# A change to a kernel

A Trainium2 kernel in raw Bass. Each change is traced through the code before it is run; then its result is given, and at the end why.

## The inputs

From the reference program:

~~~python
D_MODEL = 1024
BATCH = 1
SEQ = 512
DEPTH = 2
DEC_BATCH = 8
DEC_SEQ = 1
PAST_LEN = 1024
PAGE_SIZE = 128
N_HEADS = 16
HEAD_DIM = 64
KV_HEADS_A = 4
KV_HEADS_B = 2
G_A = N_HEADS // KV_HEADS_A
G_B = N_HEADS // KV_HEADS_B
IDX_HEADS = 8
IDX_DIM = 64
TOPK_MAX = 256
WINDOW = 128
Q_BLOCK = 128
N_BUCKETS = 32
MAX_DISTANCE = 128
D_FF = 4 * D_MODEL
ALPHA = (2 * DEPTH) ** 0.25
BETA = (8 * DEPTH) ** -0.25
N_A_LAYERS = (DEPTH + 1) // 2
N_B_LAYERS = DEPTH // 2
LN_EPS = 1e-5
NEG = -1e30
ATTN_SCALE = HEAD_DIM ** -0.5
IDX_SCALE = IDX_HEADS ** -0.5 * IDX_DIM ** -0.5
A_SIZES = [N_HEADS * HEAD_DIM, KV_HEADS_A * HEAD_DIM, KV_HEADS_A * HEAD_DIM, IDX_HEADS * IDX_DIM, IDX_DIM, IDX_HEADS]
A_IN = sum(A_SIZES)
A_SPLIT_POINTS = [int(c) for c in np.cumsum(A_SIZES)[:-1]]
B_SIZES = [N_HEADS * HEAD_DIM, KV_HEADS_B * HEAD_DIM, KV_HEADS_B * HEAD_DIM]
B_IN = sum(B_SIZES)
B_SPLIT_POINTS = [int(c) for c in np.cumsum(B_SIZES)[:-1]]
~~~

The reference program's inputs, by name, type and shape:

~~~text
x_prompt: float32 [1, 512, 1024]
x_sample: float32 [8, 1, 1024]
cache_k: float32 [1, 80, 128, 4, 64]
cache_v: float32 [1, 80, 128, 4, 64]
cache_idx_k: float32 [1, 80, 128, 64]
state_win_k: float32 [1, 8, 128, 2, 64]
state_win_v: float32 [1, 8, 128, 2, 64]
page_table: int32 [8, 8]
rel_bias_table: float32 [32, 16]
a_w_in: float32 [1, 1024, 2120]
a_w_out: float32 [1, 1024, 1024]
a_idx_ln_g: float32 [1, 64]
a_idx_ln_b: float32 [1, 64]
b_w_in: float32 [1, 1024, 1280]
b_w_out: float32 [1, 1024, 1024]
b_sink: float32 [1, 16]
ln1_g: float32 [2, 1024]
ln1_b: float32 [2, 1024]
ln2_g: float32 [2, 1024]
ln2_b: float32 [2, 1024]
mlp_w1: float32 [2, 1024, 4096]
mlp_w2: float32 [2, 4096, 1024]
~~~

## The kernel

This version passes the check below. Parts that the changes do not touch are left out, as marked.

~~~python
from contextlib import ExitStack
import math
import numpy as np
import concourse.bass as bass
from concourse import mybir
F32 = mybir.dt.float32
F32R = mybir.dt.float32r
I32 = mybir.dt.int32
ALU = mybir.AluOpType
ACT = mybir.ActivationFunctionType
AXX = mybir.AxisListType.X
P = 128
D = 1024
KT = D // P
SEQ, DB = 512, 8
TOK = SEQ + DB
TG = TOK // 2
NH, HD = 16, 64
PAST, PAGE = 1024, 128
NPG = PAST // PAGE
POOL_PAGES = 80
IDXH = 8
TOPK_P, TOPK_S = 128, 256
NB_, MAXD = 32, 128
ALPHA = (2 * 2) ** 0.25
NEG = -1e30
TAKEN = -3.0e38
EPS = 1e-5
QSCALE = HD ** -0.5
ISCALE = IDXH ** -0.5 * HD ** -0.5
QT = SEQ // P
NATW = HD + IDXH + 256
PAIRS = NH // 2
A_IN, A_OUT, MLP0, B_IN, B_OUT, MLP1, U_END = 0, 14, 22, 86, 96, 104, 168
CHUNKS = 4
SKEW = 768
POOL_LO = (8, 16)
LO_SKIP = POOL_LO[1] - POOL_LO[0]
LO_PIECES = 4
# ... lines 40 to 46 stand in the diff
STEP = (128.0 / 2048, 8.0 / 2048, 1.0 / 2048)
SLOT_OF = (2, 3, 4, 5, 6, 7, 8, 9, 12, 13, 14)
IDX_SP = 2
FIRST_TILES = {11: (0, 1, 8), 12: (1, 2, 8), 13: (2, 4, 8), 14: (4, 5, 12), 15: (5, 6, 12)}
LAST_SLOTS, FIRST_SLOTS = (2, 3, 0, 1), (4, 5, 2, 3)
STATIC_UNITS = 14
def even_on_dve(n, g, q):
    return n < 3 and (g == 0 or q == 0)
def evens(n, g, q):
    return 5 * n + 4 * g + (q + 1 if g == 0 else 1)
SEVEN = CHUNKS - 1
A11, A12, S4, A22, S3, S1, S2 = range(7)
BANK = {A12: 0, S4: 1, A22: 2, S3: 3, S1: 4, S2: 5, A11: 6}
HOME = (4, 0, 5, 1, 6, 2, 7, 3)
class Sevens:
# ... lines 62 to 76 left out
def kv_pages(n):
    if n == 12:
        return (4, NPG), (4, 4), (0, 4)
    a, b = KV_SPLIT[n]
    return (0, a), (a, b), (b, NPG)
# ... lines 82 to 94 left out
class Turns:
    def __init__(self, blocks, n0, pb, ptb, out_hi, out_lo, by_pair=False):
        self.steps = []
        if by_pair:
            self.steps = [(t, p, 2) + blocks(t) for p in range(0, PAIRS, 2) for t in range(QT)]
        else:
            for t in range(QT):
# ... lines 102 to 124 left out
def constants():
# ... lines 126 to 132 left out
    for b in range(DB):
        c[b, C_WD + 8 * b:C_WD + 8 * b + 8] = 1.0
        c[NH * b:NH * b + NH, C_SAM + b] = 1.0
        c[NH * b + 1:NH * b + NH, C_BLK + NH * b:C_BLK + NH * b + NH] = 1.0
# ... lines 137 to 139 left out
def digit_steps():
    h = np.tile(np.arange(NH, dtype=np.uint64), DB)
# ... lines 142 to 151 left out
def program(nc, io):
    with ExitStack() as ctx:
# ... lines 154 to 156 left out
        def place(name, shape, dt=F32, at=None):
            n = int(np.prod(shape[1:]))
            if at is None:
                at = words[0]
                words[0] += (n + 7) // 8 * 8
            off = (base + 31) // 32 * 32 + 4 * at
            assert off + 4 * n <= usable, (name, off + 4 * n, usable)
            return nc.alloc_sbuf_tensor_at(name, shape, dt, offset=off)
        def sem(name):
            return ctx.enter_context(nc.semaphore(name))
        UQ = place("UQ", [P, 14, TOK])
        YA = place("YA", [P, KT, TOK], at=6 * TOK)
        SEQS = place("SEQS", [16, 640], at=12 * TOK)
        X32 = place("X32", [P, KT, TOK])
        KVX = place("KVX", [P, 2, NPG, 256], at=14 * TOK)
        xw = words[0]
        XH = place("XH", [P, KT, TOK], F32R)
        XL = place("XL", [P, KT, TOK], F32R)
        KVR = [place(f"KVR{n}", [P, NPG, 256], at=xw + n * KT // 2 * TOK) for n in range(4)]
        BT = place("BT", [P, NH, 512], at=xw + 16640)
        KVB = place("KVB", [P, 4, NPG, 256], at=xw + 16640)
# ... lines 178 to 187 left out
        KVI = place("KVI", [P, 2, NPG, 256], at=hw)
        BT0 = place("BT0", [P, NH, P], at=0)
# ... lines 190 to 194 left out
        words[0] = xw + 16640 + NH * 512
        KVW = place("KVW", [P, 2, NPG, 256], at=words[0])
# ... lines 197 to 201 left out
        PTD = place("PTD", [P, NPG, P], at=rw)
        WRAW = place("WRAW", [P, 3, KT, P], at=words[0])
        words[0] += 2 * KT * P
        NAT = place("NAT", [P, 5, NATW])
        kw = words[0]
        KID = place("KID", [P, 5, 2, HD])
        KVZ = place("KVZ", [P, NPG, 256], at=kw)
# ... lines 209 to 213 left out
        SC = place("SC", [P, 3, 512], at=ww)
        MK12 = place("MK12", [P, 640], F32R, at=ww + 1536)
        MK3 = place("MK3", [P, 512], F32R, at=hw + 7600)
        RS = place("RS", [P, 2, 512], at=ww + 1536)
        VW = place("VW", [P, DB, P], at=ww)
        QBB = place("QBB", [P, DB * 144], at=ww + 1024)
        PTDB = place("PTDB", [P, P], at=ww + 2176)
        PDW = place("PDW", [P, P], at=ww + 2304)
        PBC = place("PBC", [P, 1024], at=kw)
        PTBB = place("PTBB", [P, 1024], at=kw + 1024)
        PTBC = place("PTBC", [P, 1024], at=rw)
        MP = place("MP", [P, TOK], at=ww + 1024)
        SQQ = place("SQQ", [P, 2, TG], at=ww + 1024)
        SQS = place("SQS", [P, TOK], at=ww + 1544)
        SQA = place("SQA", [P, TOK], at=ww + 2064)
# ... lines 229 to 234 stand in the diff
        HHX = place("HHX", [P, 3, 4, TG], F32R, at=0)
        HLX = place("HLX", [P, 3, 4, TG], F32R, at=14 * TOK)
        SUM1 = place("SUM1", [P, 4, TG], at=20 * TOK)
        SRAW = place("SRAW", [P, 2, 4, P], at=kw)
        SUM56 = place("SUM56", [P, 4, 2, TG], at=kw + 1024)
        HRAW = place("HRAW", [P, 3, TG], at=kw + 1024 + 2080)
        TRAW = place("TRAW", [P, 3, TG], at=kw + 1024 + 2080 + 784)
        CST = place("CST", [P, C_END])
        IDR = place("IDR", [P, P], F32R)
        CH = place("CH", [NB_, H_END - 640])
        CHS = place("CHS", [NB_, 640], at=11 * TOK - 120)
        TAB = place("TAB", [NB_, 16])
        TREP = place("TREP", [NB_, P])
        LNP = place("LNP", [P, 4, 2, KT])
        IGB = place("IGB", [P, 2, HD])
        SNK = place("SNK", [P, NH])
# ... lines 251 to 281 left out
        PS = ctx.enter_context(nc.psum_tensor("PS", [P, 8, 512], F32))
        PSF = PS[:].rearrange("p a b -> p (a b)")
        bskew = nc.dram_tensor("bias_skewed", [P, NH, SKEW], F32, kind="Internal").ap()
# ... lines 285 to 295 left out
        x_back = sem("x_back")
        mask_done, dg_done = sem("mask_done"), sem("dg_done")
        toe_out, toe_skew = sem("toe_out"), sem("toe_skew")
        toe_in = [sem(f"toe_in{t}") for t in range(QT)]
        win_in, vwin_in = sem("win_in"), sem("vwin_in")
        outs = sem("outs")
        hi_done = sem("hi_done")
        lo_pool, lo_dve = sem("lo_pool"), sem("lo_dve")
        unit_done = sem("unit_done")
        ev_act, ev_dve = sem("ev_act"), sem("ev_dve")
        relu_done = sem("relu_done")
        hh_done, hl_done = sem("hh_done"), sem("hl_done")
        x_hi, x_lo = sem("x_hi"), sem("x_lo")
        nat_mm, nat_ev = sem("nat_mm"), sem("nat_ev")
        kstat, ksd, kid = sem("kstat"), sem("ksd"), sem("kid")
# ... lines 311 to 316 stand in the diff
        r_ind, r_dig, ord_in = sem("r_ind"), sem("r_dig"), sem("ord_in")
        wd_ready, wb_ev = sem("wd_ready"), sem("wb_ev")
        top_p = sem("top_p")
        qb_ready = sem("qb_ready")
        x_used, bt_copy = sem("x_used"), sem("bt_copy")
        kv_used = sem("kv_used")
        dl_mm, d_mx, d_exp, d_p = sem("dl_mm"), sem("d_mx"), sem("d_exp"), sem("d_p")
        dt_mm, dt_ev, do_mm, do_hi, do_lo = (sem("dt_mm"), sem("dt_ev"), sem("do_mm"),
                                             sem("do_hi"), sem("do_lo"))
        qk_mm, smx, pexp, pnorm = sem("qk_mm"), sem("smx"), sem("pexp"), sem("pnorm")
        pt_mm, pt_ev, idr_ready = sem("pt_mm"), sem("pt_ev"), sem("idr_ready")
        ov_ev = sem("ov_ev")
        o_mm, o_hi, o_lo = sem("o_mm"), sem("o_hi"), sem("o_lo")
        mp_mm, mp_ev, d0_done, pre_done = (sem("mp_mm"), sem("mp_ev"), sem("d0_done"),
                                           sem("pre_done"))
# ... lines 332 to 345 left out
        def wait_product(eng, sv, p, block):
            if block in (A12, A22):
                eng.wait_ge(unit_done, sv.unit(p, block) + 1)
            else:
                eng.wait_ge(prod, sv.products(p, block))
# ... lines 351 to 355 left out
        def page_number(eng, n, pg):
            b = K_ORDER[n] if n < DB else n - DB
            return eng.value_load(PT[0:1, bass.ds(pg + b * NPG, 1)],
                                  min_val=0, max_val=POOL_PAGES - 1)
        def fetch_page(eng, n, pg, page):
            pl = KV_PLACE[n]
            done = kv_sp if eng is nc.sync else kv_pool if eng is nc.gpsimd else kv_act
            cache = io["cacheK"] if n < DB else io["cacheV"]
            dst = kv_place(n)[:, bass.ds(pg, 1), :]
            eng.dma_start(dst.rearrange("p o n -> p (o n)"),
                          cache[bass.ds(page, 1), :, :].rearrange("o p n -> (o p) n")
                          ).then_inc(done[pl], 16)
        def load_page(eng, n, pg):
            fetch_page(eng, n, pg, page_number(eng, n, pg))
        def load_index_page(eng, half, c, pg, done):
            page = eng.value_load(PT[0:1, bass.ds(c * 16 + (8 * half + pg), 1)],
                                  min_val=0, max_val=POOL_PAGES - 1)
            eng.dma_start(IK[HD * half:HD * half + HD, bass.ds(c, 1), pg * P:(pg + 1) * P],
                          io["cacheI"][bass.ds(page, 1), :, :].rearrange("o d k -> d o k")
                          ).then_inc(done, 16)
        def page_numbers(eng, q, samples):
            return {n: [page_number(eng, n, pg) for pg in range(*kv_pages(n)[q])]
                    for n in samples}
        def load_sample(eng, q, n, numbers):
            for pg, page in zip(range(*kv_pages(n)[q]), numbers[n]):
                fetch_page(eng, n, pg, page)
        def load_first_values(eng, q, numbers):
            eng.wait_ge(x_used, 1)
            for n in V_HALF:
                load_sample(eng, q, n, numbers)
        def load_values(eng, q, numbers):
            eng.wait_ge(unit_done, A_OUT)
            for n in V_LATE:
                if kv_before(n):
                    eng.wait_ge(kv_used, kv_before(n))
                load_sample(eng, q, n, numbers)
        masks = (MK0[:], MK12[:, 0:256], MK12[:, 256:640], MK3[:])
        turns_a = Turns(lambda t: (0, t + 1), 0, [PB[:, n] for n in range(3)],
                        [PTB[:, n] for n in range(2)], XH, XL)
        turns_b = Turns(lambda t: (max(t - 1, 0), t + 1), turns_a.N, (PBB[:, 0], PBB[:, 1], PBC[:]),
                        (PTBB[:], PTBC[:]), HH, HL, by_pair=True)
        def quad_banks(j):
            return PS[:, j:j + 5:4, 0:TG]
        TB, HSB = TF[:].bitcast(I32), HSF[:].bitcast(I32)
        block = ctx.enter_context(nc.Block())
        @block.sync
        def _(sp):
            def load_unit(u, slot):
                sp.dma_start(WRAW[:, slot, :, :].rearrange("p k m -> p (k m)"),
                             io["wall"][bass.ds(u, 1), :, :].rearrange("o p n -> (o p) n")
# ... lines 406 to 419 left out
            with sp.Fori(4 - IDX_SP, 4) as c:
                for pg in range(NPG):
                    load_index_page(sp, 1, c, pg, idx_sp)
            sp.wait_ge(seq_ev, 1)
            sp.dma_start(bseq, SEQS[:]).then_inc(toe_out, 16)
# ... lines 425 to 427 left out
            def early(i, s):
                sp.wait_ge(lo_dve, i * 2 + (s - 1))
                load_unit(i * 2 + s, s)
                for n in ((4, 5), (0, 1))[s]:
                    for q in range(2):
                        load_page(sp, n, i * 2 + (q - 2))
            with sp.Fori(1, POOL_LO[0] // 2) as i:
# ... lines 435 to 437 left out
            sp.wait_ge(toe_out, 16)
            for i0 in range(0, P, 32):
                sp.dma_start(bass.AP(tensor=bskew.tensor, offset=i0 * (NH * SKEW + 1),
                                     ap=[[NH * SKEW + 1, 32], [SKEW, NH], [1, 640]]),
                             bass.AP(tensor=bseq.tensor, offset=0,
                                     ap=[[0, 32], [640, NH], [1, 640]])).then_inc(toe_skew, 16)
            early(POOL_LO[0] // 2, 1)
            sp.wait_ge(toe_skew, 16 * 4)
            sp.wait_ge(is_relu, 3 * IDXH)
# ... lines 447 to 465 left out
            sp.dma_start(io["vp"], NAT[:, 0:QT, HD + IDXH:NATW]).then_inc(outs, 16)
            sp.dma_start(io["vs"], NAT[0:DB, 4, HD + IDXH:NATW]).then_inc(outs, 16)
# ... lines 468 to 473 left out
            with sp.Fori(POOL_LO[1] // 2 + 1, B_IN // 2 + 4) as i:
# ... lines 475 to 481 left out
            sp.dma_start(io["wv"], NAT[:, QT - 1, 0:P]).then_inc(outs, 16)
            later_units(B_IN // 2 + 4)
            for b in range(DB):
                sp.dma_start(VW[P - 1:P, b, :], NAT[b:b + 1, 4, 0:P]).then_inc(vwin_in, 16)
# ... lines 486 to 492 left out
            with sp.Fori(B_OUT // 2 + 2, U_END // 2) as i:
# ... lines 494 to 497 left out
                    k, c = slice(2 * q, 2 * q + 2), slice(TG * g, TG * g + TG)
                    sp.dma_start(io["yT"][:, k, c], X32[:, k, c]).then_inc(outs, 16)
            sp.wait_ge(outs, 16 * (9 + 8))
        @block.gpsimd
        def _(pool):
            nc.gpsimd.memset(NAT[:, 4, :], 0.0).then_inc(z_nat, 1)
            nc.gpsimd.memset(QB[:], 0.0).then_inc(z_qb, 1)
            pool.wait_ge(pt_in, 16)
            for half in range(2):
                for c in range(4 - half * IDX_SP):
                    for pg in range(NPG):
                        load_index_page(pool, half, c, pg, idx_in)
            def low_part(u, slot):
                pool.wait_ge(hi_done, u + 1)
                for q in range(LO_PIECES):
                    k = slice(q * KT // LO_PIECES, (q + 1) * KT // LO_PIECES)
# ... lines 514 to 522 stand in the diff
            for pg in range(4):
                load_page(pool, 3, pg)
            for u in range(POOL_LO[0], A_OUT):
                low_part(u, u % 2)
                if u < POOL_LO[0] + 4:
                    load_page(pool, 3, 4 + u - POOL_LO[0])
            load_first_values(pool, 1, numbers)
            load_values(pool, 1, numbers)
            for u in range(A_OUT, POOL_LO[1]):
                low_part(u, u % 2)
            pool.wait_ge(bt_back, 16)
            for h in range(NH):
                nc.gpsimd.tensor_tensor(BT[:, h, 256:512], BT[:, h, 256:512],
                                        CST[:, C_WIN:C_WIN + 2 * P], ALU.add
                                        ).then_inc(bwin, 1)
        @block.tensor
        def _(pe):
# ... lines 540 to 643 left out
            def mlp(n, base, ev_base):
# ... lines 645 to 650 left out
                def first_half(c, i0):
                    if c < SEVEN:
                        if i0 < 3:
                            with pe.Fori(i0, 3) as i:
                                two(c * 16 + i * 2)
                        two(c * 16 + 6, apart=True)
                    else:
                        with pe.Fori(i0, 4) as i:
# ... lines 659 to 812 left out
            for k in range(KT):
                if k % 2 == 0:
                    pe.wait_ge(x_in[k // 2], 32)
                for t in range(5):
                    m = P if t < QT else DB
# ... lines 818 to 827 left out
            items = [(t, h) for t in range(1, QT) for h in range(IDXH)]
            spans = ((0, 512), (512, 1024), (1024, 1025))
            def index_scores(n0, n1):
                for n in range(n0, n1):
                    t, h = items[n]
                    if n >= 4:
                        pe.wait_ge(is_relu, n - 3)
# ... lines 835 to 838 left out
            def sample_scores():
                pe.wait_ge(is_relu, len(items))
# ... lines 841 to 848 left out
            def sample_sums():
                for n, (c0, c1) in enumerate(spans):
# ... lines 851 to 860 left out
            for u in range(STATIC_UNITS):
                if u == 2:
                    pe.wait_ge(kid, 1)
                    for t in range(QT):
# ... lines 865 to 918 left out
            def sample_out(b):
                return PS[32 * (b % 4):32 * (b % 4) + NH, 6 + b // 4, 0:256]
            def sample_values():
                pe.wait_ge(d_p, 1)
                for k in range(NPG):
# ... lines 924 to 929 left out
                for b in range(DB):
                    pe.matmul(sample_out(b), PNEW[:, NH * b:NH * b + NH],
                              NAT[0:DB, 4, HD + IDXH:NATW], start=True, stop=False)
                pe.wait_ge(dt_ev, 2)
                for quad in (range(0, 4), range(4, 8)):
                    for b in quad:
                        wait_kv(DB + b)
                    for k in range(NPG):
                        for b in quad:
                            mm = pe.matmul(sample_out(b), PTD[:, k, NH * b:NH * b + NH],
                                           kv_place(DB + b)[:, k, :], start=False,
                                           stop=(k == NPG - 1))
                            if k == NPG - 1:
# ... lines 943 to 957 left out
            prompt_attention(turns_a, lambda p: 4 + p // 4,
                             lambda kb, p, e: NAT[:, kb, 72 + HD * (2 * (p // 4) + e):
# ... lines 960 to 965 left out
            def turn_values():
                for t in range(QT):
# ... lines 968 to 990 left out
            def sample_b(i):
# ... lines 992 to 1002 left out
                if i == 13:
                    pe.wait_ge(dt_ev, 3)
                    pe.wait_ge(vwin_in, 16 * DB)
                    for b in range(DB):
                        mm = pe.matmul(PS[:, 1, P + b * NH:P + (b + 1) * NH], VW[:, b, :],
                                       PTDB[:, b * NH:(b + 1) * NH], start=True, stop=True)
# ... lines 1009 to 1025 left out
            prompt_attention(turns_b, lambda p: 4,
                             lambda kb, p, e: NAT[:, kb, HD * e:HD * e + HD], sample_b,
# ... lines 1028 to 1032 left out
        def _(act):
# ... lines 1034 to 1041 left out
            def mlp(n, base, ev_base, nxt):
# ... lines 1043 to 1046 left out
                def rectify(c, m, amid=None, after_high=None):
# ... lines 1048 to 1054 left out
                    nc.scalar.activation(RL[:].rearrange("p (g t) -> p g t", g=2),
                                         src, ACT.Relu).then_inc(relu_done, 1)
# ... lines 1057 to 1075 left out
                def start_sums(g, *ks):
# ... lines 1077 to 1079 left out
                    for k in ks:
                        nc.scalar.activation(YA[:, k:k + 2, c], X32[:, k:k + 2, c], ACT.Copy,
                                             scale=float(ALPHA)).then_inc(ya_init, 1)
# ... lines 1083 to 1113 left out
                def first_tiles():
                    pair = 4 * SEVEN * layer
                    def relu(m):
# ... lines 1117 to 1119 left out
                        nc.scalar.activation(RL[:].rearrange("p (g t) -> p g t", g=2),
                                             quad_banks(m), ACT.Relu).then_inc(relu_done, 1)
# ... lines 1122 to 1175 left out
            def last_units(n, b, ev, nxt):
# ... lines 1177 to 1204 left out
                def odd(g, q):
                    c = slice(TG * g, TG * g + TG)
                    act.wait_ge(scaled, 8 * n + 4 * g + q + 1)
                    for k in range(2 * q + even_on_dve(n, g, q), 2 * q + 2):
                        ins = nc.scalar.activation(X32[:, k, c], YA[:, k, c], ACT.Identity,
                                                   scale=LNP[:, n, 0, k:k + 1],
# ... lines 1211 to 1226 left out
                nc.scalar.activation(MP[:].rearrange("p (g t) -> p g t", g=2), PS[:, 4:6, 0:TG],
                                     ACT.Copy, scale=float(KT)).then_inc(mp_ev, 1)
# ... lines 1229 to 1285 left out
            def prompt_attention(tn, sink, between=None, evict=None, split=None):
                n0 = tn.n0
                def exps(i):
                    t, p, pairs, lo, hi = tn.steps[i]
                    act.wait_ge(smx, n0 + i + 1)
                    for j, (e, g, at) in enumerate(tn.heads_at(i)):
# ... lines 1292 to 1314 left out
                def normalise_second(i):
# ... lines 1316 to 1321 left out
                    nc.scalar.activation(x, x, ACT.Copy, scale=SM[:, i % 3, 1:2]
# ... lines 1323 to 1346 left out
                act.wait_ge(x_in[q], 32)
                k = slice(2 * q, 2 * q + 2)
                ins = nc.scalar.activation(XH[:, k, :], X32[:, k, :], ACT.Copy)
            ins.then_inc(x_hi, 1)
            high_part(0, 0)
            high_part(1, 1)
            act.wait_ge(z_nat, 1)
            for t in range(5):
                m = P if t < QT else DB
                act.wait_ge(nat_mm, t + 1)
                nc.scalar.activation(NAT[0:m, t, :], PS[0:m, t, 0:NATW], ACT.Copy
                                     ).then_inc(nat_ev, 1)
            act.wait_ge(seq_mm, 1)
            nc.scalar.activation(SEQS[:], PSF[0:16, 3072:3072 + 640], ACT.Copy
                                 ).then_inc(seq_ev, 1)
# ... lines 1362 to 1377 stand in the diff
                        nc.scalar.activation(SR[:, c0:c1], PSF[0:HD, 2048 + c0:2048 + c1],
                                             ACT.Relu).then_inc(ds_relu, 1)
                    act.wait_ge(ds_sum, 1)
# ... lines 1381 to 1391 stand in the diff
                else:
                    nc.scalar.activation(UQ[:, u, :].rearrange("p (g t) -> p g t", g=2),
                                         banks(u % 2), ACT.Copy, scale=QSCALE
                                         ).then_inc(ev_act, 1)
                if u == 2:
                    act.wait_ge(kit_mm, 1)
                    nc.scalar.activation(KIT[:, 0:512], PS[:, 4, :], ACT.Copy
                                         ).then_inc(kit_ev, 1)
                    nc.scalar.activation(KIT[:, 512:520], PS[:, 5, 0:DB], ACT.Copy
                                         ).then_inc(kit_ev, 1)
                    nc.scalar.activation(
                        WB[:].rearrange("p (b h) -> p b h", b=DB),
                        PS[0:HD, 6, 0:DB].rearrange("p (b o) -> p b o", o=1).broadcast_to(
                            [HD, DB, NH]), ACT.Copy).then_inc(wb_ev, 1)
                if u == 3:
                    act.wait_ge(kid, 1)
                    act.dma_start(io["kip"], KID[:, 0:QT, 0, :]).then_inc(outs, 16)
                    act.dma_start(io["kis"], KID[0:DB, 4, 0, :]).then_inc(outs, 16)
                if u == 8:
                    act.wait_ge(outs, 16 * 2)
                    act.wait_ge(ikn_ready, 1)
                    with act.Fori(0, 4) as pg:
                        load_page(act, 12, pg)
# ... lines 1415 to 1420 stand in the diff
                c0, c1 = 384 - P * t, 512 - P * t
                act.dma_start(BT[:, :, c0:c1], bskew[:, :, 127 + c0:127 + c1]
                              ).then_inc(toe_in[t], 16)
            act.wait_ge(kv_used, DB)
            act.wait_ge(toe_in[0], 16)
            nc.scalar.activation(BT[:, :, 384:512], BT0[:], ACT.Copy).then_inc(bt_copy, 1)
            act.wait_ge(d_mx, 1)
            nc.scalar.activation(PD[:], PD[:], ACT.Exp, bias=DST[:, 1:2],
                                 accum_out=DST[:, 2:3]).then_inc(d_exp, 1)
            act.wait_ge(dt_mm, 1)
            nc.scalar.activation(PNEW[:], PS[0:DB, 6, 0:P], ACT.Copy).then_inc(dt_ev, 1)
            nc.scalar.activation(PTD[:].rearrange("p k r -> p (k r)"), PSF[:, 2048:2048 + 1024],
                                 ACT.Copy).then_inc(dt_ev, 1)
            act.wait_ge(toe_skew, 16 * 4)
            load_bias(1)
# ... lines 1436 to 1462 left out
            for j in range(4):
                act.wait_ge(unit_done, B_IN + j + 1)
                nc.scalar.activation(UQ[:, 4 + j, :].rearrange("p (g t) -> p g t", g=2),
                                     quad_banks(j), ACT.Copy,
                                     scale=QSCALE if j >= 2 else 1.0).then_inc(ev_act, 1)
            act.wait_ge(vt_mm, 1)
            for t in range(QT):
                nc.scalar.activation(NAT[:, t, 0:P], PS[:, 4, t * P:(t + 1) * P], ACT.Copy
                                     ).then_inc(vt_ev, 1)
            nc.scalar.activation(NAT[0:DB, 4, 0:P], PS[0:DB, 5, 0:P], ACT.Copy).then_inc(vt_ev, 1)
            def query_evict(j):
                if j % 2 and j < 12:
                    l = 4 + j // 2
                    act.wait_ge(unit_done, B_IN + l + 1)
                    nc.scalar.activation(UQ[:, 4 + l, :].rearrange("p (g t) -> p g t", g=2),
                                         banks(0), ACT.Copy, scale=QSCALE).then_inc(ev_act, 1)
# ... lines 1479 to 1502 left out
        def _(dve):
# ... lines 1504 to 1509 left out
            def low_part(u, slot):
                if isinstance(u, int):
                    dve.wait_ge(hi_done, u + 1)
                V.tensor_tensor(WLO[:, slot], WRAW[:, slot], WHI[:, slot].bitcast(F32),
                                ALU.subtract).then_inc(lo_dve, 1)
            def banks(slot):
                return PS[:, 2 * slot:2 * slot + 2, 0:TG]
            def mlp(n, base, ev_base, nxt):
# ... lines 1518 to 1520 left out
                def square(c, m, out):
# ... lines 1522 to 1525 left out
                    V.tensor_tensor(out, RL[:].rearrange("p (g t) -> p g t", g=2),
                                    src, ALU.mult).then_inc(ev_dve, 1)
# ... lines 1528 to 1533 left out
                def next_low(c, m):
                    if m < 5 and not (c == 0 and m < 4) or c == SEVEN:
                        low_part(base + 16 * c + m + 2, m % 2)
# ... lines 1537 to 1576 left out
                def first_tiles():
                    pair = 4 * SEVEN * layer
                    raw = HRAW[:, 0:3:2, :]
                    def square_of(m, out):
                        dve.wait_ge(relu_done, sq0 + m + 1)
                        V.tensor_tensor(out, RL[:].rearrange("p (g t) -> p g t", g=2),
                                        quad_banks(m), ALU.mult).then_inc(ev_dve, 1)
# ... lines 1584 to 1605 left out
                def weight_sum(sv, p, block):
# ... lines 1607 to 1616 left out
                    elif block == S1:
                        dve.wait_ge(s_sum, 3 * q + 1)
                        V.tensor_tensor(SRAW[:].rearrange("p s k m -> p s (k m)"),
                                        WRAW[:, 1:3, 0:4].rearrange("p s k m -> p s (k m)"),
                                        a22.rearrange("p (o k) m -> p o (k m)", o=1).broadcast_to(
                                            [P, 2, 4 * P]), ALU.add).then_inc(s_sum, 1)
# ... lines 1623 to 1641 left out
                def take(sv, p, block):
# ... lines 1643 to 1646 left out
                    if block in (A12, A22):
                        to = YA[:, 2 * p + (block == A22), :].rearrange("p (g t) -> p g t", g=2)
                    else:
                        to = SUM1[:, p:p + 1, :] if block == A11 else SUM56[:, p]
                    if sv.c == 0 and block in (A11, S1):
                        ins = V.tensor_copy(to, src)
                    else:
                        ins = V.tensor_tensor(to, to, src, ALU.add)
                    ins.then_inc(ev_dve if block in (A12, A22) else acc, 1)
                for c in range(SEVEN):
# ... lines 1657 to 1685 left out
                    for p in range(4):
# ... lines 1687 to 1695 left out
                        else:
# ... lines 1697 to 1701 left out
                            else:
                                low_part(first, 0)
# ... lines 1704 to 1706 left out
                            else:
                                low_part(first + 1, 1)
# ... lines 1709 to 1717 left out
                for m in range(8):
# ... lines 1719 to 1726 left out
                    if m < len(steps):
                        if m:
                            dve.wait_ge(comb, 7 * layer + m)
                        to, more = steps[m]
                        V.tensor_tensor(to, to, more, ALU.add).then_inc(comb, 1)
# ... lines 1732 to 1734 left out
            def last_units(n, b, ev, residual, nxt):
# ... lines 1736 to 1742 left out
                def shift(k0, k1):
                    y = YA[:, k0:k1, :]
                    mp = MP[:].rearrange("p (o t) -> p o t", o=1).broadcast_to([P, k1 - k0, TOK])
                    if residual:
                        ins = V.scalar_tensor_tensor(out=y, in0=X32[:, k0:k1, :],
                                                     scalar=float(ALPHA), in1=mp,
                                                     op0=ALU.mult, op1=ALU.subtract)
# ... lines 1750 to 1752 left out
                def tile(k, pre):
# ... lines 1754 to 1756 left out
                    V.tensor_tensor(ya, ya, banks(k % 2), ALU.add).then_inc(ev_dve, 1)
                def half_tile(g, j):
# ... lines 1759 to 1763 left out
                    V.tensor_tensor(ya, ya, PS[:, 4 * g + j, 0:TG], ALU.add
                                    ).then_inc(ev_dve if g else q_ev, 1)
                sums = [9 * n]
                def add_y(k, c):
                    dve.wait_ge(ys_done, sums[0])
                    V.tensor_tensor(YS[:, c], YS[:, c], YA[:, k, c], ALU.add).then_inc(ys_done, 1)
                    sums[0] += 1
                squares = [9 * n]
                def add_square(src, c, done):
# ... lines 1773 to 1775 left out
                    V.tensor_tensor(SQS[:, c], SQS[:, c], src, ALU.add).then_inc(sqs_done, 1)
# ... lines 1777 to 1797 left out
                def norm(g, q):
# ... lines 1799 to 1803 left out
                    V.tensor_tensor(y, y, r, ALU.mult).then_inc(scaled, 1)
                def even(g, q):
# ... lines 1806 to 1810 left out
                    V.tensor_scalar(X32[:, k, c], YA[:, k, c], LNP[:, n, 0, k:k + 1],
                                    LNP[:, n, 1, k:k + 1], ALU.mult, ALU.add
# ... lines 1813 to 1825 left out
                if residual:
                    V.scalar_tensor_tensor(out=halves(YA[:, 0, :]), in0=halves(X32[:, 0, :]),
                                           scalar=float(ALPHA), in1=banks(0), op0=ALU.mult,
                                           op1=ALU.add).then_inc(ev_dve, 1)
                else:
                    V.tensor_tensor(halves(YA[:, 0, :]), halves(YA[:, 0, :]), banks(0), ALU.add
# ... lines 1832 to 1843 left out
                V.tensor_tensor(YS[:], YA[:, 0, :], YA[:, 1, :], ALU.add).then_inc(ys_done, 1)
# ... lines 1845 to 1921 left out
            def prompt_attention(tn, sink, between=None, split=None):
                n0 = tn.n0
                def softmax_in(i):
# ... lines 1925 to 1933 left out
                    for j, (e, g, at) in enumerate(tn.heads_at(i)):
                        off = 384 - t * P + lo * P
                        h = b_heads(p + g)[e] if sink else a_heads(p + g)[e]
                        add = BT[:, h, off:off + w] if t or sink else BT0[:, h, :]
                        lg = tn.logits_at(i) + at
                        ins = V.tensor_tensor_reduce(out=tn.pb[i % 3][:, at:at + w],
                                                     in0=PSF[:, lg:lg + w], in1=add,
                                                     scale=1.0, scalar=TAKEN,
                                                     op0=ALU.add, op1=ALU.max,
# ... lines 1943 to 1951 left out
                    V.tensor_scalar(NMX[:, i % 3, 0:2 * pairs], mx, -1.0, None, ALU.mult
                                    ).then_inc(smx, 1)
                def normalise(i):
# ... lines 1955 to 1957 left out
                    if sink:
                        after(V.tensor_tensor(sm, sm, SKE[:, i % 3, 0:2 * pairs], ALU.add))
# ... lines 1960 to 1964 left out
                def scale_heads(i):
# ... lines 1966 to 1970 left out
                    for j, (e, g, at) in enumerate(heads):
                        x = tn.pb[i % 3][:, at:at + (hi - lo) * P]
                        ins = V.tensor_scalar(x, x, SM[:, i % 3, j:j + 1], None, ALU.mult)
# ... lines 1974 to 2007 left out
            for u in range(2):
                low_part(u, u)
# ... lines 2010 to 2012 left out
            V.tensor_tensor(WD[:].rearrange("p (b h) -> p b h", b=DB),
                            NAT[0:DB, 4:5, HD:HD + IDXH].broadcast_to([DB, DB, IDXH]),
                            CST[0:DB, C_WD:C_WD + HD].rearrange("p (b h) -> p b h", b=DB),
                            ALU.mult).then_inc(wd_ready, 1)
            for t in range(5):
                ins = V.bn_stats(KST[:, t, :], NAT[:, t, 0:HD])
# ... lines 2019 to 2030 left out
            after(V.tensor_tensor(z, NAT[:, :, 0:HD], over_d(KMV[:, :, 0]), ALU.subtract))
            after(V.tensor_tensor(z, z, over_d(KSD[:]), ALU.mult))
            after(V.tensor_tensor(z, z, over_t(IGB[:, 0, :]), ALU.mult))
            after(V.tensor_tensor(z, z, over_t(IGB[:, 1, :]), ALU.add))
            V.tensor_copy(KID[:, :, 1, :], z).then_inc(kid, 1)
            def sample_queries():
                dve.wait_ge(kit_ev, 2)
                dve.wait_ge(idx_in, 16 * NPG * (8 - IDX_SP))
                dve.wait_ge(idx_sp, 16 * NPG * IDX_SP)
                for half in range(2):
                    r = slice(HD * half, HD * half + HD)
                    ins = V.tensor_copy(
                        IK[r, :, 1024:1025],
                        KIT[r, SEQ:TOK].rearrange("p (c s) -> p c s", s=2)[:, :, half:half + 1])
                ins.then_inc(ikn_ready, 1)
                dve.wait_ge(z_qb, 1)
                dve.wait_ge(ev_act, 4)
                qv = QB[:, 0:320].rearrange("p (c x) -> p c x", x=80)
                for half in range(2):
                    for par in range(2):
                        src = UQ[HD * par:HD * par + HD, 0:4, SEQ:TOK].rearrange(
                            "p f (c s) -> p c s f", s=2)
                        ins = V.tensor_copy(qv[HD * half:HD * half + HD, :, 8 * half + par:
                                               8 * half + par + 8:2][:, :, 0:4], src[:, :, half, :])
                ins.then_inc(qib_ready, 1)
            items = [(t, h) for t in range(1, QT) for h in range(IDXH)]
            for u in range(2, 6):
# ... lines 2058 to 2080 stand in the diff
                after(V.scalar_tensor_tensor(out=d, in0=d, scalar=float(ISCALE), in1=caus,
                                             op0=ALU.mult, op1=ALU.add))
            V.tensor_copy(MK0[:], caus).then_inc(top_p, 1)
            left = [(t, i, half) for t in range(1, QT) for i in range(TOPK_P // 8)
                    for half in range(2)]
            def prompt_halves(count):
                for _ in range(min(count, len(left))):
# ... lines 2088 to 2093 stand in the diff
                    if i == TOPK_P // 8 - 1:
                        to_mask(sc, masks[t]).then_inc(top_p, 1)
            def prompt_rounds(count):
                prompt_halves(2 * count)
            def count_from(src, junk, r, threshold):
# ... lines 2099 to 2106 stand in the diff
                    after(V.tensor_tensor(TB[:, 1:2], TB[:, 0:1], HSB[:, r:r + 1], ALU.bitwise_xor))
                count_from(DS[:], MSK[:], r, TF[:, 1:2] if r else HSF[:, 0:1])
                prompt_rounds(1)
                dve.wait_ge(r_dig, r + 1)
                after(V.tensor_copy(TB[:, 2:3], PS[:, 7, r:r + 1]))
                if r == 0:
                    after(V.tensor_scalar(TB[:, 2:3], TB[:, 2:3], 28, None,
                                          ALU.logical_shift_left))
                    after(V.tensor_scalar(TB[:, 3:4], TB[:, 2:3], 31, 1, ALU.arith_shift_right,
                                          ALU.logical_shift_right))
                    after(V.scalar_tensor_tensor(out=TB[:, 0:1], in0=TB[:, 3:4], scalar=-1,
                                                 in1=TB[:, 2:3], op0=ALU.bitwise_xor,
                                                 op1=ALU.bitwise_xor))
                else:
                    after(V.scalar_tensor_tensor(out=TB[:, 0:1], in0=TB[:, 2:3],
# ... lines 2122 to 2125 left out
            after(V.scalar_tensor_tensor(out=MSK[:], in0=DS[:], scalar=TF[:, 0:1], in1=ORD[:],
                                         op0=ALU.is_equal, op1=ALU.mult))
            after(V.scalar_tensor_tensor(out=MSK[:], in0=DS[:], scalar=TF[:, 0:1], in1=MSK[:],
                                         op0=ALU.is_gt, op1=ALU.add))
            for i in range(STEPS):
                r = DIGITS + i
                if i:
                    after(V.tensor_tensor(TF[:, 1:2], TF[:, 0:1], HSF[:, r:r + 1], ALU.add))
                count_from(MSK[:], DS[:], r, TF[:, 1:2] if i else HSF[:, r:r + 1])
                prompt_rounds(1 if i else 2)
                dve.wait_ge(r_dig, r + 1)
                if i:
                    after(V.scalar_tensor_tensor(out=TF[:, 0:1], in0=PS[:, 7, r:r + 1],
                                                 scalar=STEP[i], in1=TF[:, 0:1], op0=ALU.mult,
                                                 op1=ALU.add))
                else:
                    after(V.tensor_scalar(TF[:, 0:1], PS[:, 7, r:r + 1], STEP[0], None, ALU.mult))
            V.tensor_scalar(MSK[:], MSK[:], TF[:, 0:1], NEG, ALU.is_lt, ALU.mult
                            ).then_inc(mask_done, 1)
            dve.wait_ge(mask_done, 1)
            prompt_rounds(5)
# ... lines 2147 to 2165 left out
            prompt_rounds(5)
            def sample_max(n, logits, sink):
                dve.wait_ge(dl_mm, n)
                if n == 1:
                    after(V.tensor_tensor_reduce(out=PD[:], in0=logits, in1=MSK[:], scale=1.0,
                                                 scalar=TAKEN, op0=ALU.add, op1=ALU.max,
# ... lines 2172 to 2176 left out
                V.tensor_scalar(DST[:, 1:2], DST[:, 0:1], -1.0, None, ALU.mult).then_inc(d_mx, 1)
            def sample_normalise(n, probs, sink):
                dve.wait_ge(d_exp, n)
                if sink:
                    after(V.tensor_tensor(DST[:, 2:3], DST[:, 2:3], DST[:, 3:4], ALU.add))
                after(V.reciprocal(DST[:, 2:3], DST[:, 2:3]))
                V.tensor_scalar(probs, probs, DST[:, 2:3], None, ALU.mult).then_inc(d_p, 1)
            sample_max(1, PSF[:, 2048:2048 + 1025], False)
            prompt_rounds(1)
            sample_normalise(1, PD[:], False)
            dve.wait_ge(d_p, 1)
            V.tensor_scalar(DG[:], ident, PD[:, 1024:1025], None, ALU.mult).then_inc(dg_done, 1)
            def sample_a(i):
                if i == -1:
                    prompt_rounds(7)
# ... lines 2192 to 2211 left out
            dve.wait_ge(bwin, NH)
            def next_low(j):
                if j % 2 == 0 and j <= 10 or j == 17:
                    low_part(B_IN + 5 + min(j, 12) // 2, (min(j, 12) // 2 + 1) % 2)
# ... lines 2216 to 2251 left out
def kernel(**inputs):
    import concourse.bacc as bacc
    from concourse.bass_utils import run_bass_kernel_spmd
    a = {k: np.asarray(v) for k, v in inputs.items()}
# ... lines 2256 to 2284 left out
    arrays = {
# ... lines 2286 to 2297 left out
        "snk": np.broadcast_to(a["b_sink"], (P, NH)),
# ... lines 2299 to 2306 left out
    out_shapes = {"yT": (P, KT, TOK), "kT": (P, 2, TOK), "vp": (P, QT, 256), "vs": (DB, 256),
                  "kip": (P, QT, HD), "kis": (DB, HD), "wkT": (P, P), "wv": (P, P),
# ... lines 2309 to 2311 left out
    for n, v in arrays.items():
        feeds[n] = np.ascontiguousarray(v)
        io[n] = nc.dram_tensor(n, v.shape, mybir.dt.from_np(v.dtype), kind="ExternalInput").ap()
    for n, s in out_shapes.items():
# ... lines 2316 to 2320 left out
    blocks = lambda v, w: v.transpose(1, 0, 2).reshape(1, 1, QT, P, *w)
    return (y[:SEQ].reshape(1, SEQ, D), y[SEQ:].reshape(DB, 1, D),
            k[:SEQ].reshape(1, 1, QT, P, 4, HD), blocks(r["vp"], (4, HD)), blocks(r["kip"], (HD,)),
# ... lines 2324 to 2328 left out
~~~

## The check

Each version is built for the chip and then run in the instruction-level simulator with its race detector on. The run must end, and the outputs must be finite and agree with the reference within bounds. A version can fail by a data race, a semaphore race, a deadlock, NaN or inf, wrong values, a read of memory that it has not written, or a refusal by the build. The simulator fills memory that was never written with NaN and refuses most reads of bytes that still belong to an earlier tile.

## Change 1, to the kernel above

~~~diff
--- before.py
+++ after.py
@@ -40,7 +40,7 @@
 K_ORDER = (0, 2, 4, 6, 1, 3, 5, 7)
 KV_PLACE = (9, 10, 7, 8, 0, 1, 2, 3, 4, 5, 6, 12, 13, 11, 14, 9)
 PLACES = 15
-KV_SPLIT = ((8, 8), (8, 8), (0, 0), (0, 8), (8, 8), (8, 8), (0, 8), (0, 8),
+KV_SPLIT = ((8, 8), (8, 8), (0, 0), (0, 8), (8, 8), (8, 8), (0, 8), (0, 0),
             (4, 6), (4, 6), (4, 6), (4, 6), (8, 8), (4, 6), (4, 6), (4, 6))
 V_HALF, V_LATE = (8, 10), (9, 11, 13, 14, 15)
 DIGITS, STEPS = 8, 3
@@ -229,6 +229,8 @@
         SQB = place("SQB", [P, TOK], at=rw + TOK)
         WQ = place("WQ", [P, 2, KT, P], F32R, at=0)
         WK = place("WK", [P, 2, KT, P], F32R, at=kw)
+        RS2 = place("RS2", [P, IDXH, 3 * P], at=8 * TOK)
+        RS3 = place("RS3", [P, IDXH, 4 * P], at=xw + 16640 + 4096)
         WBT = place("WBT", [P, NH, 512], F32R, at=xw + 16640)
         RNH = place("RNH", [P, 8, 4, P], F32R, at=xw + 16640)
         RNL = place("RNL", [P, 8, 4, P], F32R, at=xw + 16640 + 8 * 512)
@@ -311,6 +313,7 @@
         kit_mm, kit_ev = sem("kit_mm"), sem("kit_ev")
         seq_mm, seq_ev = sem("seq_mm"), sem("seq_ev")
         is_mm, is_relu, is_acc = sem("is_mm"), sem("is_relu"), sem("is_acc")
+        is_scaled, is_pool = sem("is_scaled"), sem("is_pool")
         qib_ready, ikn_ready = sem("qib_ready"), sem("ikn_ready")
         ds_mm, ds_relu, ds_sum = sem("ds_mm"), sem("ds_relu"), sem("ds_sum")
         ds_ev = sem("ds_ev")
@@ -514,9 +517,18 @@
                     nc.gpsimd.tensor_tensor(WLO[:, slot, k], WRAW[:, slot, k],
                                             WHI[:, slot, k].bitcast(F32),
                                             ALU.subtract).then_inc(lo_pool, 1)
-            for n in (6, 7):
-                for pg in range(NPG):
-                    load_page(pool, n, pg)
+            for t in (2, 3):
+                for h in range(1, IDXH):
+                    n = 7 * (t - 2) + h - 1
+                    pool.wait_ge(is_scaled, IDXH * (t - 2) + h + 1)
+                    if n:
+                        pool.wait_ge(is_pool, n)
+                    sc = SC[:, t - 1, 0:(t + 1) * P]
+                    nc.gpsimd.tensor_tensor(sc, sc, (RS2, RS3)[t - 2][:, h, :], ALU.add
+                                            ).then_inc(is_pool, 1)
+            pool.wait_ge(is_pool, 14)
+            for pg in range(NPG):
+                load_page(pool, 6, pg)
             numbers = page_numbers(pool, 1, V_HALF + V_LATE)
             pool.wait_ge(ds_mm, 3)
             nc.gpsimd.memset(QB[:], 0.0).then_inc(z_qb, 1)
@@ -1362,16 +1374,26 @@
             act.wait_ge(kstat, 1)
             nc.scalar.activation(KSD[:], KMV[:, :, 1], ACT.Sqrt, bias=EPSC[:]).then_inc(ksd, 1)
             items = [(t, h) for t in range(1, QT) for h in range(IDXH)]
+            def weigh(t):
+                act.wait_ge(is_relu, IDXH * t)
+                for h in range(IDXH):
+                    rs = (RS2, RS3)[t - 2][:, h, :]
+                    nc.scalar.activation(SC[:, t - 1, 0:(t + 1) * P] if h == 0 else rs, rs,
+                                         ACT.Copy, scale=NAT[:, t, HD + h:HD + h + 1]
+                                         ).then_inc(is_scaled, 1)
             for u in range(STATIC_UNITS):
                 if u == 5:
                     for n, (t, h) in enumerate(items):
                         act.wait_ge(is_mm, n + 1)
-                        if n >= 2:
+                        if 2 <= n < IDXH:
                             act.wait_ge(is_acc, n - 1)
-                        nc.scalar.activation(RS[:, n % 2, 0:(t + 1) * P],
-                                             PS[:, 4 + n % 4, 0:(t + 1) * P], ACT.Relu
+                        if n == IDXH:
+                            act.wait_ge(toe_out, 16)
+                        to = RS[:, n % 2, 0:2 * P] if t == 1 else (RS2, RS3)[t - 2][:, h, :]
+                        nc.scalar.activation(to, PS[:, 4 + n % 4, 0:(t + 1) * P], ACT.Relu
                                              ).then_inc(is_relu, 1)
                 if u == 6:
+                    weigh(2)
                     numbers = page_numbers(act, 2, V_HALF + V_LATE)
                     for n, (c0, c1) in enumerate(((0, 512), (512, 1024), (1024, 1025))):
                         act.wait_ge(ds_mm, n + 1)
@@ -1381,11 +1403,14 @@
                     nc.scalar.activation(DS[:], PSF[:, 2048:2048 + 1025], ACT.Copy,
                                          scale=float(ISCALE)).then_inc(ds_ev, 1)
                     act.dma_start(ORD[:], io["ord"]).then_inc(ord_in, 16)
+                    weigh(3)
                 if u == A_OUT - 1:
                     load_first_values(act, 2, numbers)
                 act.wait_ge(unit_done, u + 1)
                 if u + 2 < A_OUT:
                     high_part(u + 2, u % 2)
+                if u == 8:
+                    act.wait_ge(is_pool, 7)
                 if u < 6:
                     nc.scalar.activation(UQ[:, u, :].rearrange("p (g t) -> p g t", g=2),
                                          banks(u % 2), ACT.Copy).then_inc(ev_act, 1)
@@ -1415,6 +1440,11 @@
                 if 6 <= u < 8:
                     with act.Fori(4 * (u % 2), 4 * (u % 2) + 4) as pg:
                         load_page(act, 2, pg)
+                if u == 9:
+                    act.wait_ge(is_pool, 14)
+                if 9 <= u < 11:
+                    with act.Fori(4 * (u - 9), 4 * (u - 9) + 4) as pg:
+                        load_page(act, 7, pg)
             nc.scalar.activation(PNEW[0:1, 0:1], EPSC[0:1, :], ACT.Exp)
             load_values(act, 2, numbers)
             def load_bias(t):
@@ -2058,23 +2088,21 @@
                 low_part(u, u % 2)
             def to_mask(sc, mask):
                 return V.tensor_scalar(mask, sc, -2.0e38, NEG, ALU.is_gt, ALU.mult)
-            for n, (t, h) in enumerate(items):
-                if n == 8:
-                    low_part(6, 0)
-                if n == 16:
-                    sample_queries()
-                dve.wait_ge(is_relu, n + 1)
-                w = (t + 1) * P
-                wi = NAT[:, t, HD + h:HD + h + 1]
+            for h in range(IDXH):
+                dve.wait_ge(is_relu, h + 1)
+                wi = NAT[:, 1, HD + h:HD + h + 1]
                 if h == 0:
-                    ins = V.tensor_scalar(SC[:, t - 1, 0:w], RS[:, n % 2, 0:w], wi, None, ALU.mult)
+                    ins = V.tensor_scalar(SC[:, 0, 0:2 * P], RS[:, 0, 0:2 * P], wi, None, ALU.mult)
                 else:
-                    ins = V.scalar_tensor_tensor(out=SC[:, t - 1, 0:w], in0=RS[:, n % 2, 0:w],
-                                                 scalar=wi, in1=SC[:, t - 1, 0:w],
+                    ins = V.scalar_tensor_tensor(out=SC[:, 0, 0:2 * P], in0=RS[:, h % 2, 0:2 * P],
+                                                 scalar=wi, in1=SC[:, 0, 0:2 * P],
                                                  op0=ALU.mult, op1=ALU.add)
                 ins.then_inc(is_acc, 1)
-                dve.wait_ge(is_acc, n + 1)
-            for t in range(1, QT):
+                dve.wait_ge(is_acc, h + 1)
+            low_part(6, 0)
+            def finish_scores(t):
+                if t > 1:
+                    dve.wait_ge(is_pool, 7 * (t - 1))
                 V.tensor_scalar(SC[:, t - 1, 0:t * P], SC[:, t - 1, 0:t * P], float(ISCALE), None,
                                 ALU.mult)
                 d = SC[:, t - 1, t * P:(t + 1) * P]
@@ -2088,6 +2116,8 @@
                     t, i, half = left.pop(0)
                     sc = SC[:, t - 1, 0:(t + 1) * P]
                     if half == 0:
+                        if i == 0:
+                            finish_scores(t)
                         after(V.max(MX8[:], sc))
                         continue
                     after(V.match_replace(sc, MX8[:], sc, TAKEN))
@@ -2099,8 +2129,11 @@
                 after(V.tensor_scalar(junk, src, threshold, None, ALU.is_ge, ALU.add,
                                       accum_out=CNT[:]))
                 V.tensor_scalar(IND[:], CNT[:], TOPK_S - 0.5, None, ALU.is_ge).then_inc(r_ind, 1)
-            prompt_rounds(10)
+            prompt_rounds(6)
+            sample_queries()
+            prompt_rounds(7)
             low_part(7, 1)
+            prompt_rounds(1)
             dve.wait_ge(ds_ev, 1)
             for r in range(DIGITS):
                 if r:
~~~

### Trace

1. The hunks in order.
   - `KV_SPLIT[7]` goes from (0, 8) to (0, 0).
   - `RS2` ([P,8,384] at word 8*TOK) and `RS3` ([P,8,512] at xw+16640+4096) appear.
   - Semaphores `is_scaled` and `is_pool` appear.
   - GpSimd drops the page loads of n=6,7, gains 14 adds into `SC[:,1]` and `SC[:,2]`, then loads n=6.
   - ScalarE gains `weigh(t)`, a new relu target from n=8, waits on `is_pool` at u=8 and u=9, and loads of n=7.
   - VectorE keeps only t=1 scores, turns the scaling into `finish_scores(t)`, and moves `sample_queries` and the round counts.

2. Split of n=7. `kv_pages(7)` with (0, 0) gives (0,0), (0,0), (0,8), so all eight pages belong to the third queue. ScalarE loads pages 0..3 at u=9 and 4..7 at u=10, with `done = kv_act`. n=2 has the same (0, 0) split and a ScalarE loop. n=6 stays (0, 8), and GpSimd still loads eight pages. The counting inside `wait_kv` is left out. Place 3 occurs once in `KV_PLACE`, so its count is 8 DMAs of 16.

3. Extent of `RS2`. 8*520 = 4160, plus 8*384 = 3072, ends at 7232, below 14*520 = 7280. It lies over `UQ[:,8..13]`, `YA`, `CHS` (5600..6240) and `SEQS` (6240..6880). Does the first relu write at n=8 hit a live `SEQS`? ScalarE first executes `act.wait_ge(toe_out, 16)`. The printed increment of that semaphore is the DMA `bseq, SEQS[:]`, and the full 16 means it has finished. That DMA followed `seq_ev`, which follows `seq_mm`, so the matmul using `CHS` is also past. Other placements in left-out lines cannot be checked.

4. The far end of `RS2`. Unit evacuations write `UQ[:,u]` on ScalarE. Units 6 and 7 end at word 4160, just below `RS2`. Unit 8 is preceded by `act.wait_ge(is_pool, 7)`, the count of GpSimd's t=2 adds, which are the last readers of h=1..7. Row h=0 was read by ScalarE itself, and add n=0 waited for `is_scaled` 2. That overlap is ordered.

5. Extent of `RS3`. It covers words 4096..8192 of `BT`/`KVB`, so `KVB[:,2]` and `KVB[:,3]`. `kv_place` is left out; `KV_PLACE[6]` = 2 and `KV_PLACE[7]` = 3 fit that half, and `early` fills n=4,5, places 0,1. The old code loaded n=6,7 at GpSimd's start with no wait beyond `pt_in`, so on that mapping nothing older lives there. Refill: n=6 comes after `pool.wait_ge(is_pool, 14)`, n=7 after `act.wait_ge(is_pool, 14)`. The DMA is asynchronous to ScalarE, so its own h=0 read matters: add n=7 waits `is_scaled` 10, above the 9 that h=0 gives, and `is_pool` 14 implies it.

6. Relu loop by hand.
   - n=0,1: no wait, `RS` slots 0,1.
   - n=2: `is_acc` 1, slot 0 freed by accumulation 0.
   - n=7: `is_acc` 6, which frees slot 1 of n=5.
   - n=8 (t=2, h=0): `RS2[:,0,:]`, 384 wide against `PS[:,4,0:384]`.
   - n=16: `RS3[:,0,:]`, 512 wide; n=23: `RS3[:,7,:]`.

   The loop writes each `RS2`/`RS3` row once, so no `is_acc` wait is needed to free a slot. PE still waits `is_relu` n-3 before reusing a bank.

7. `weigh(2)` waits `is_relu` 16, meaning n=8..15 are complete; `weigh(3)` waits 24. Row h=0 goes to `SC[:,t-1]`, the rest scale in place. The scale is an fp32 [P,1] column of `NAT`, which ScalarE wrote before those relus; the Trainium skill's ScalarE page allows per-partition pointer operands and calls that queue strict FIFO, and the completed later relu covers it.

8. GpSimd adds. n=0: `is_scaled` 2. n=1: `is_scaled` 3 and `is_pool` 1. n=6: `is_scaled` 8, `is_pool` 6. n=7: `is_scaled` 10, `is_pool` 7. n=13: `is_scaled` 16, `is_pool` 13. Each add waits for the former one, as consecutive Pool instructions need where they depend. Operands are all fp32 in SBUF; no PSUM is touched.

9. VectorE takes t=2 through `finish_scores(2)`, which waits `is_pool` 7; t=3 waits 14. The first `tensor_scalar` scales columns 0..t*P without `after`, and the next op touches the disjoint diagonal with `after`. In-order completion on VectorE then covers both before `V.max`. For t=1, `dve.wait_ge(is_acc, 8)` has passed. `caus` is also used outside the function, so the name resolves.

10. `MK12` shares words with `RS`. The t=1 mask is written in round 16, after rounds 6+7+1 = 14 and two digit rounds. All eight `RS` uses ended before those rounds, so the earlier mask overwrites nothing live there. `MK3` may come up to four rounds earlier; its neighbours at `hw` are left out.

11. Lost implied ordering. Formerly relu 23 waited `is_acc` 22, which put it after `sample_queries` at n=16. SP waits `is_relu` 24 and then enters left-out lines, possibly loading `BT0` over `UQ[:,0:4]`, which `sample_queries` reads. Could that load overtake it? SP first runs `early(POOL_LO[0] // 2, 1)`, with `lo_dve` >= 4*2+0 = 8. The eighth increment is `low_part(7, 1)`, placed after `sample_queries` in VectorE's order. That wait supplies the order again.

12. Cycles. VectorE's `low_part(6)` needs `hi_done` 7, issued at u=4; `low_part(7)` needs 8, issued at u=5 after relus that want `is_acc` only up to 6. `sample_queries` needs `idx_in`, whose GpSimd DMAs precede the adds. ScalarE at u=6 needs `ds_mm`, so `qib_ready` at most, which comes before VectorE's wait on `ds_ev`. GpSimd's 14 adds need only `weigh(3)` at u=6, before ScalarE's waits at u=8 and 9. GpSimd's `low_part(8)` follows, with `hi_done` 9 from the end of u=6. No cycle is printed.

13. Late n=7. Its last pages follow `unit_done` 11. The sample logits need query heads that units 6..13 produce, so a consumer ahead of unit 10 is implausible; the exact PE lines are left out. `QB`'s second memset is later, but its `z_qb` increment remains.

14. Weighing: no printed line yields a fault. The riskiest new access is relu into `RS2` over `SEQS`, closed by `act.wait_ge(toe_out, 16)`; next is the reuse of `RS3` by page loads, closed by the `is_pool` 14 waits. The remaining risk is an alias or an order in left-out lines, which could show as a data race. The forecast is a pass.

Verdict before the run: it passes the check (chance of passing: 81 in 100).

### Result

The version passed the check.

## Why change 1 passed

A near version failed with a data race:

~~~text
RaceCondition: Single-core race (core 0)
WRITE(RS3_110) without proper synchronization with prior op READ(WHI_78) which is DVE instruction #35, but this WRITE is only synchronized with DVE instructions through #32.
Prior Instruction I-13444 : DVE TensorTensor wait:S[hi_done]>=7 out=[dt.float32r@WLO_79_set:[[2048, 128], [1, 1024]]] in=[dt.float32@WRAW_83_set:[[3072, 128], [1, 1024]], dt.float32@WHI_78_set:[[2048, 128], [1, 1024]]] op=AluOpType.subtract  update:S[lo_dve]++1
[cut]
~~~

From that version to this one:

~~~diff
--- before.py
+++ after.py
@@ -41,5 +41,5 @@
 KV_PLACE = (9, 10, 7, 8, 0, 1, 2, 3, 4, 5, 6, 12, 13, 11, 14, 9)
 PLACES = 15
-KV_SPLIT = ((8, 8), (8, 8), (0, 0), (0, 8), (8, 8), (8, 8), (0, 8), (0, 8),
+KV_SPLIT = ((8, 8), (8, 8), (0, 0), (0, 8), (8, 8), (8, 8), (0, 8), (0, 0),
             (4, 6), (4, 6), (4, 6), (4, 6), (8, 8), (4, 6), (4, 6), (4, 6))
 V_HALF, V_LATE = (8, 10), (9, 11, 13, 14, 15)
@@ -231,5 +231,5 @@
         WK = place("WK", [P, 2, KT, P], F32R, at=kw)
         RS2 = place("RS2", [P, IDXH, 3 * P], at=8 * TOK)
-        RS3 = place("RS3", [P, IDXH, 4 * P], at=xw + 16640 + NH * 512)
+        RS3 = place("RS3", [P, IDXH, 4 * P], at=xw + 16640 + 4096)
         WBT = place("WBT", [P, NH, 512], F32R, at=xw + 16640)
         RNH = place("RNH", [P, 8, 4, P], F32R, at=xw + 16640)
@@ -389,5 +389,4 @@
         def load_values(eng, q, numbers):
             eng.wait_ge(unit_done, A_OUT)
-            eng.wait_ge(is_pool, 2 * 7)
             for n in V_LATE:
                 if kv_before(n):
@@ -519,6 +518,4 @@
                                             WHI[:, slot, k].bitcast(F32),
                                             ALU.subtract).then_inc(lo_pool, 1)
-            for pg in range(NPG):
-                load_page(pool, 6, pg)
             for t in (2, 3):
                 for h in range(1, IDXH):
@@ -530,6 +527,7 @@
                     nc.gpsimd.tensor_tensor(sc, sc, (RS2, RS3)[t - 2][:, h, :], ALU.add
                                             ).then_inc(is_pool, 1)
+            pool.wait_ge(is_pool, 14)
             for pg in range(NPG):
-                load_page(pool, 7, pg)
+                load_page(pool, 6, pg)
             numbers = page_numbers(pool, 1, V_HALF + V_LATE)
             pool.wait_ge(ds_mm, 3)
@@ -1443,4 +1441,9 @@
                     with act.Fori(4 * (u % 2), 4 * (u % 2) + 4) as pg:
                         load_page(act, 2, pg)
+                if u == 9:
+                    act.wait_ge(is_pool, 14)
+                if 9 <= u < 11:
+                    with act.Fori(4 * (u - 9), 4 * (u - 9) + 4) as pg:
+                        load_page(act, 7, pg)
             nc.scalar.activation(PNEW[0:1, 0:1], EPSC[0:1, :], ACT.Exp)
             load_values(act, 2, numbers)
~~~

The weakest place is where `RS3` sits. Its 4096 words start at `xw + 16640 + 4096`, so they end exactly where `BT`'s `NH * 512` = 8192 words end.

The near version put `RS3` at `xw + 16640 + NH * 512`. The message shows that this overlapped `WHI`: a write of `RS3` had no order with a VectorE subtract that waits `hi_done` >= 7. That is `low_part(6, 0)`. The writer is cut from the message; likely it is ScalarE's relu at n=16. From n=8 on that relu no longer waits on `is_acc`, and no printed wait ties it to that `lo_dve` increment.

The move takes `RS3` off `WHI` but onto the second half of `KVB`. `KV_PLACE` 2 and 3, samples 6 and 7, go there if `kv_place`, which is left out, maps them so. Their loads therefore had to wait for the adds, whereas the near version issued sample 6 before them and sample 7 after them with no wait on `is_pool`: `pool.wait_ge(is_pool, 14)` precedes sample 6, and `act.wait_ge(is_pool, 14)` at u=9 precedes sample 7. `KV_SPLIT[7]` = (0, 0) gives ScalarE all eight pages.

The deciding rule comes from the message and the code: aliased bytes need a semaphore path from the last reader to the next writer when the two are on different engines.

On a chip. No chip run of this version is shown, and a pass in the simulator leaves that open.

The trace in hindsight. No step's conclusion is false here, but step 7 credits the wrong page: the ScalarE page allows the pointer operands yet does not call that queue strict FIFO, which the PSUM and TensorE pages state. Step 5 decided it: it put `RS3` inside `BT`/`KVB` and followed both page loads to a wait on `is_pool` 14, after the last reader. Recounting gives the same values: `RS2` ends at 7232, add n=7 waits `is_scaled` 10, and `early` waits `lo_dve` 8.

Steps 2, 3, 5, 10 and 13, among others, leaned on left-out lines (`wait_kv`, other placements, `kv_place`, the neighbours of `MK3`, the sample's consumer). Step 9 leaned on the unprinted body of `after`. The pass settles these for the simulator's race detector only. Step 5 did not ask what lies past `BT`, where the near version met `WHI`.

To carry over. When a scratch buffer is laid over other storage and its writer loses a wait, list every buffer sharing those bytes and find the semaphore that orders the last earlier reader before the write and the last scratch reader before the refill.
